# A change to a kernel

A Trainium2 kernel in raw Bass. Each change is traced through the code before it is run; then its result is given, and at the end why.

## The inputs

From the reference program:

~~~python
D_MODEL = 1024
BATCH = 1
SEQ = 512
DEPTH = 2
SSM_WIDTH = D_MODEL // 4
MLSTM_WIDTH = D_MODEL // 4
NSA_WIDTH = D_MODEL // 2
D_MIX = SSM_WIDTH + MLSTM_WIDTH + NSA_WIDTH
SSM_GROUP = 16
SSM_GROUPS = SSM_WIDTH // SSM_GROUP
SSM_STATE = 64
DT_MIN = 1e-3
DT_MAX = 1e-1
MLSTM_HEADS = 4
MLSTM_HEAD_DIM = MLSTM_WIDTH // MLSTM_HEADS
MLSTM_CHUNK = 128
MLSTM_CONV = 4
NSA_HEAD_DIM = 64
NSA_HEADS = NSA_WIDTH // NSA_HEAD_DIM
NSA_KV_GROUPS = 2
NSA_KV_WIDTH = NSA_KV_GROUPS * NSA_HEAD_DIM
CMP_BLOCK = 32
CMP_STRIDE = 16
CMP_HIDDEN = 256
SEL_BLOCK = 64
SEL_TOPN = 8
WINDOW = 256
Q_BLOCK = 128
FORCE_SCORE = 1e4
NEG_INF = -1e30
ROPE_THETA = 500000.0
ROPE_DIMS = NSA_HEAD_DIM // 4
D_FF = 4 * D_MODEL
EPS = 1e-6
D_IN = SSM_WIDTH + 4 * MLSTM_WIDTH + 2 * MLSTM_HEADS + NSA_WIDTH + 6 * NSA_KV_WIDTH + 3 * NSA_HEADS
kernel_name = 'hybrid_s5_mlstm_nsa_sandwich'
F32 = jnp.float32
~~~

The reference program's inputs, by name, type and shape:

~~~text
x: float32 [1, 512, 1024]
positions: int32 [1, 512]
ln_mix_pre: float32 [2, 1024]
ln_mix_post: float32 [2, 1024]
ln_mlp_pre: float32 [2, 1024]
ln_mlp_post: float32 [2, 1024]
w_in: float32 [2, 1024, 2592]
w_out: float32 [2, 1024, 1024]
ssm_lambda_re: float32 [2, 16, 64]
ssm_lambda_im: float32 [2, 16, 64]
ssm_b_re: float32 [2, 16, 64, 16]
ssm_b_im: float32 [2, 16, 64, 16]
ssm_c_re: float32 [2, 16, 16, 64]
ssm_c_im: float32 [2, 16, 16, 64]
ssm_d: float32 [2, 256]
ssm_log_dt: float32 [2, 16]
ssm_w_glu: float32 [2, 256, 256]
mlstm_conv: float32 [2, 4, 512]
mlstm_b_i: float32 [2, 4]
mlstm_b_f: float32 [2, 4]
cmp_pe_k: float32 [2, 32, 64]
cmp_w1_k: float32 [2, 2048, 256]
cmp_w2_k: float32 [2, 256, 64]
cmp_pe_v: float32 [2, 32, 64]
cmp_w1_v: float32 [2, 2048, 256]
cmp_w2_v: float32 [2, 256, 64]
gn_ssm: float32 [2, 256]
gn_mlstm: float32 [2, 256]
gn_nsa: float32 [2, 512]
mlp_w1: float32 [2, 1024, 4096]
mlp_w2: float32 [2, 4096, 1024]
~~~

## The kernel

This version passes the check below. Parts that the changes do not touch are left out, as marked.

~~~python
from contextlib import ExitStack
import concourse.bass as bass
from concourse import mybir
F32 = mybir.dt.float32
F32R = mybir.dt.float32r
I32 = mybir.dt.int32
ALU = mybir.AluOpType
ACT = mybir.ActivationFunctionType
AX = mybir.AxisListType.X
P = 128
DEPTH, D, T = 2, 1024, 512
NT = T // P
KD = D // P
SSM, MLS, NSA = D // 4, D // 4, D // 2
NG, GH, NP_ = 16, 16, 64
NJ = NG * NP_ // P
L = P
MH, HD, KCONV = 4, 64, 4
NH, NGR = NSA // HD, 2
R = NH // NGR
CB, CS_, CHID = 32, 16, 256
NCMP = T // CS_ - CB // CS_ + 1
WIN = 256
FF = 4 * D
EPS = 1e-6
NEG = -2.0 ** 99
THETA, ROT = 500000.0, HD // 8
D_IN = SSM + 4 * MLS + 2 * MH + NSA + 6 * NGR * HD + 3 * NH
ZF = SSM + 2 * MLS
ZT = D_IN - ZF
ZV, ZO, ZI, ZFG, ZQ = 0, MLS, 2 * MLS, 2 * MLS + MH, 2 * MLS + 2 * MH
ZKC = ZQ + NSA
GW = NGR * HD
ZVC, ZKS, ZVS, ZKW, ZVW = (ZKC + n * GW for n in range(1, 6))
ZG = ZKC + 6 * GW
R_PRE, R_MLP, R_GN, R_D, R_CONV = 0, 8, 16, 24, 26
R_PEK, R_PEV = R_CONV + 4 * KCONV, R_CONV + 4 * KCONV + CB // 2
R_LR = R_PEV + CB // 2
R_LI = R_LR + NJ
R_DT = 96
NROW = R_DT + NJ
TWO_PI = 6.283185307179586
# ... lines 43 to 45 left out
ROUND = 1.5 * 2.0 ** 23
ROUND13 = 1.5 * 2.0 ** 10
PI_IN = 3.1415925
NRAW, NSPLIT = 6, 4
(S_DT, S_X, S_MAG, S_TH, S_R, S_ABS, S_SIN, S_COS, S_ARE, S_AIM, S_DEN, S_RDEN, S_E, S_GRE, S_GIM, S_RHI, S_RLO,
 S_IRE, S_IIM, S_T0, S_T1, S_T2, S_T3) = range(23)
N_ROWS, N_PARAMS = 12, 9
COMPRESSED, SELECTED, WINDOW = range(3)
def key_tiles(i):
    return ([(SELECTED, n) for n in range(i + 1)] + [(WINDOW, n) for n in range(max(0, i - WIN // P), i + 1)]
            + [(COMPRESSED, 0)])
def reduce_angle(dve, link, out, angle, whole):
    link(dve.tensor_scalar(whole, angle, 1.0 / TWO_PI, ROUND, ALU.mult, ALU.add))
    link(dve.tensor_scalar(whole, whole, ROUND, None, ALU.subtract))
    for c in (C1, C2, C3):
        link(dve.scalar_tensor_tensor(out, whole, -c, angle, ALU.mult, ALU.add))
        angle = out
    link(dve.tensor_scalar(out, out, PI_IN, -PI_IN, ALU.min, ALU.max))
def absolute(dve, out, x):
    return dve.scalar_tensor_tensor(out, x, -1.0, x, ALU.mult, ALU.max)
def low(dve, g, fl, fh, sq_t, s):
    dve.wait_ge(s["f_hi"], g + 1)
    dve.tensor_tensor(fl[:, g % 16], sq_t[:, g % 2], fh[:, g % 16].bitcast(F32), ALU.subtract).then_inc(s["f_lo"], 1)
def weight_units(t, layer):
    units = []
    cols = [(0, 512), (512, ZF)] + [(ZF + a, min(ZF + a + 512, D_IN)) for a in range(0, ZT, 512)]
# ... lines 72 to 91 left out
def build(nc, t, out):
    ctx = ExitStack()
    with ctx:
        at = [nc.sbuf_base]
        place = {}
        def over(name, shape, under, dt=F32):
            return nc.alloc_sbuf_tensor_at(name, shape, dt, offset=place[under])
        def sb(name, shape, dt=F32):
            place[name] = at[0]
            size = 4
            for n in shape[1:]:
                size *= n
            size = (size + 31) // 32 * 32
            tensor = nc.alloc_sbuf_tensor_at(name, shape, dt, offset=at[0])
            at[0] += size
            return tensor
        at[0] = (at[0] + 31) // 32 * 32
        h = sb("h", [P, NT, D])
        xh = sb("xh", [P, KD, T], F32R)
        xl = sb("xl", [P, KD, T], F32R)
        raw = sb("raw", [P, NRAW, 512])
        wh = sb("wh", [P, NSPLIT, 512], F32R)
        wl = sb("wl", [P, NSPLIT, 512], F32R)
        fbuf = sb("fbuf", [P, NT, D])
        gpost = sb("gpost", [P, 2, D])
        junk = over("junk", [P, D], "xl")
        ident = sb("ident", [P, P])
        mask = sb("mask", [P, 512])
        wmask = sb("wmask", [P, 384])
        cmask = sb("cmask", [P, NT, 32])
        cvalid = sb("cvalid", [P, 1])
        nident = sb("nident", [P, P])
# ... lines 124 to 134 left out
        stepi = sb("stepi", [P, L + 1], I32)
        consts = sb("consts", [P, 2])
        posi = sb("posi", [P, NT], I32)
        posf = sb("posf", [P, NT])
        cosr = sb("cosr", [P, NT, ROT])
        sinr = sb("sinr", [P, NT, ROT])
        prow = sb("prow", [NROW, P])
        pcol = sb("pcol", [P, NROW])
        dt8 = sb("dt8", [NROW, 2])
        gateb = sb("gateb", [MH, 2])
        wglu = sb("wglu", [P, 2, SSM])
        w2c = sb("w2c", [P, 2, 2, HD])
        bnat = sb("bnat", [P, 2, NJ, GH])
        cnat = sb("cnat", [P, 2, 2, NP_])
        stat = sb("stat", [P, 4, NT])
# ... lines 150 to 226 left out
        ps = [ctx.enter_context(nc.psum_tensor(f"ps{n}", [P, 512], F32)) for n in range(8)]
        def sems(text):
            made = {name: ctx.enter_context(nc.semaphore(name)) for name in text.split()}
            numbers = [x.num for x in made.values()]
            assert numbers == list(range(numbers[0], numbers[0] + len(numbers)))
            return made, range(numbers[0], numbers[0] + len(numbers))
        once, _ = sems("x_landed x_squared pool_made rope_ready rope_trig setup_steps stored")
        s, layer_sems = sems("""
            rows_landed params_landed raw_landed0 raw_landed1 raw_landed2 raw_landed3 raw_landed4 raw_landed5
            w_hi w_lo w_used whole_used evacuated f_sum f_gain
            act_steps dve_steps cols_turned cols_ready ssq msq rms normed turned x_hi x_lo h_new
            f_relu f_sq f_hi f_lo
            gains_landed bank_done bank_out s5_dt s5_ang s5_trig s5_phase s5_table s5_nat s5_natT s5_mats s5_bu s5_rot s5_x s5_y
            s5_ypre s5_gelu s5_glu s5_sig s5_sq s5_ms s5_rt s5_done
            m_pad conv_steps m_conv m_conv_k m_qk m_gateT m_fx m_ln m_rows m_exp m_colT m_bc m_cols m_arg m_w m_s m_p m_kT m_kw
            m_va n_va m_chunk m_state m_nu m_so m_out
            n_rope n_qa n_qT n_q n_ql n_kT n_kh n_k n_flat n_hid n_kcT n_kch n_kc n_gate
# ... lines 244 to 246 left out
        def chain(engine, semaphore):
            count = [0]
            def link(instruction):
                count[0] += 1
                instruction.then_inc(semaphore, 1)
                engine.wait_ge(semaphore, count[0])
            return link
        wmaskT_f = over("wmaskT_f", [P, 3, P], "z")
        cmaskT_f = over("cmaskT_f", [P, NT, P], "su")
        with nc.Block() as block:
            @block.sync
            def _(sp):
                sp.dma_start(h[:], t["x"][0].rearrange("(i p) d -> p i d", p=P)).then_inc(once["x_landed"], 16)
                sp.dma_start(posi[:], t["positions"][0].rearrange("(i p) -> p i", p=P),
                             allow_slow_non_contiguous=True).then_inc(once["x_landed"], 16)
                sp.wait_ge(once["x_landed"], 32)
            @block.gpsimd
            def _(pool):
                link = chain(pool, once["pool_made"])
                def keep_where(tile, pattern, base, mult, fill, op=ALU.is_ge):
                    link(pool.affine_select(out=tile, in_=tile, pattern=pattern, base=base,
                                            channel_multiplier=mult, compare_op=op, fill=fill))
                for tile, value in ((ident, 0.0), (mask, 0.0), (wmask, 0.0), (cmask, 0.0), (cvalid, 1.0), (nident, 0.0),
                                    (maskT, 0.0), (bones, 1.0 / GH), (sel, 0.0), (sel2, 0.0), (keep, 1.0),
                                    (prow, 0.0), (wmaskT_f, 0.0), (cmaskT_f, 0.0)):
                    link(pool.memset(tile[:], value))
                link(pool.memset(consts[:, 0:1], TWO_PI / 4))
                link(pool.memset(consts[:, 1:2], EPS))
                for n in range(ROT):
                    link(pool.memset(small[:, 0, n:n + 1], THETA ** (-2.0 * n / (2 * ROT))))
                keep_where(ident[:], [[-1, P]], 0, 1, 1.0, ALU.not_equal)
                keep_where(mask[:, 384:512], [[-1, P]], 0, 1, NEG)
                keep_where(wmask[:, 256:384], [[-1, P]], 0, 1, NEG)
                keep_where(wmask[:, 0:128], [[1, P]], -1, -1, NEG)
                keep_where(cmask[:], [[P, NT], [-CS_, 32]], 1 - CB, 1, NEG)
                keep_where(cvalid[:], [[0, 1]], 1 - CB, 1, 0.0)
                keep_where(nident[:], [[-1, P]], 0, 1, -1.0, ALU.not_equal)
                keep_where(wmaskT_f[:, 0], [[-1, P]], -1, 1, NEG)
                keep_where(wmaskT_f[:, 2], [[1, P]], 0, -1, NEG)
                keep_where(cmaskT_f[:], [[P, NT], [1, P]], 1 - CB, -CS_, NEG)
                keep_where(cmaskT_f[:], [[0, NT], [0, P]], NCMP - 1, -1, NEG)
                keep_where(maskT[:], [[1, P]], 0, -1, NEG)
                keep_where(bones[:].rearrange("p (b c) -> p b c", c=GH), [[-GH, P // GH], [0, GH]], 0, 1, 0.0)
                keep_where(bones[:].rearrange("p (b c) -> p b c", c=GH), [[GH, P // GH], [0, GH]], GH - 1, -1, 0.0)
                keep_where(sel[:], [[-1, MH], [0, P]], 0, 1, 1.0, ALU.not_equal)
                keep_where(sel2[:].rearrange("k a (b c) -> k a b c", b=2), [[-2, 2], [-1, 2], [0, HD]], 0, 1, 1.0,
                           ALU.not_equal)
                keep_where(keep[:].rearrange("k (a b) -> k a b", b=L), [[0, NT], [1, L]], 0, 0, 0.0, ALU.not_equal)
                link(pool.iota(stepi[:], [[1, L + 1]], base=0, channel_multiplier=0))
            N_POOL = 14 + 2 + ROT + 17 + 1
            @block.vector
            def _(dve):
                link = chain(dve, once["setup_steps"])
                dve.wait_ge(once["pool_made"], N_POOL)
                link(dve.tensor_copy(steps[:], stepi[:]))
                for parity in range(2):
                    link(dve.tensor_reduce(par[:, parity:parity + 1], bones[:, GH * parity:P:2 * GH], AX, ALU.add))
                link(dve.tensor_scalar(par[:, 0:2], par[:, 0:2], float(GH), None, ALU.mult))
                link(dve.tensor_scalar(par[:, 2:4], par[:, 0:2], -1.0, None, ALU.mult))
                link(dve.tensor_copy(identr[:], ident[:]))
                link(dve.tensor_scalar(onesr[:], ident[:], 0.0, 1.0, ALU.mult, ALU.add))
                link(dve.tensor_copy(wmaskT[:], wmaskT_f[:]))
                link(dve.tensor_copy(cmaskT[:], cmaskT_f[:]))
                dve.wait_ge(once["x_landed"], 32)
                link(dve.tensor_copy(posf[:], posi[:]))
                link(dve.tensor_tensor(sinr[:], posf[:].unsqueeze(2).to_broadcast([P, NT, ROT]),
                                       small[:, 0:1, :].to_broadcast([P, NT, ROT]), ALU.mult))
                reduce_angle(dve, link, sinr[:], sinr[:], cosr[:])
                absolute(dve, cosr[:], sinr[:]).then_inc(once["rope_ready"], 1)
            @block.scalar
            def _(act):
                act.wait_ge(once["rope_ready"], 1)
                act.activation(cosr[:], cosr[:], ACT.Sin, bias=consts[:, 0:1], scale=-1.0).then_inc(once["rope_trig"], 1)
                act.activation(sinr[:], sinr[:], ACT.Sin).then_inc(once["rope_trig"], 1)
                act.wait_ge(once["rope_trig"], 2)
                act.wait_ge(once["x_landed"], 32)
                for i in range(NT):
                    act.activation(junk[:], h[:, i], ACT.Square, accum_out=stat[:, 0, i:i + 1]).then_inc(once["x_squared"], 1)
                    act.wait_ge(once["x_squared"], i + 1)
        with nc.Fori(0, DEPTH) as layer:
            with nc.Block() as block:
# ... lines 328 to 331 left out
                N_SPLIT = len(splits)
                def unit_tile(n, ring=None):
                    return raw[:, n % NRAW, 0:units[n][2]]
                def landed(engine, n):
                    engine.wait_ge(raw_landed[n % NRAW], 16 * (n // NRAW + 1))
                blocks = []
                first = 0
# ... lines 339 to 348 left out
                B_IN, B_OUT = 0, 6
                in_banks = [4, 2, 4, 4, 4, 4]
                B_UP, B_DOWN = (8, 14), (12, 18)
                N_IN = 6 * KD
# ... lines 353 to 355 left out
                LAG = 3
# ... lines 357 to 366 left out
                N_VA = 4 + 1 + 2 * NT + 2
                @block.sync
                def _(sp):
                    def load(tile, src, slow=False, landed="params_landed"):
                        params.append(sp.dma_start(tile, src, allow_slow_non_contiguous=slow).then_inc(s[landed], 16))
                    def load_unit(n):
                        src, kind, width = units[n]
                        tile = unit_tile(n)
                        if kind == "whole":
                            tile = tile.rearrange("p (j c) -> p j c", j=2)
                        sp.dma_start(tile, src).then_inc(raw_landed[n % NRAW], 16)
                    params = []
                    load_unit(0)
                    for row, src in (
                        (R_PRE, t["ln_mix_pre"][layer].rearrange("(k p) -> k p", p=P)),
                        (R_MLP, t["ln_mlp_pre"][layer].rearrange("(k p) -> k p", p=P)),
                        (R_GN, t["gn_ssm"][layer].rearrange("(k p) -> k p", p=P)),
                        (R_GN + 2, t["gn_mlstm"][layer].rearrange("(k p) -> k p", p=P)),
                        (R_GN + 4, t["gn_nsa"][layer].rearrange("(k p) -> k p", p=P)),
                        (R_D, t["ssm_d"][layer].rearrange("(k p) -> k p", p=P)),
                        (R_CONV, t["mlstm_conv"][layer].rearrange("k (c p) -> (k c) p", p=P)),
                        (R_PEK, t["cmp_pe_k"][layer].rearrange("(j q) d -> j (q d)", q=2)),
                        (R_PEV, t["cmp_pe_v"][layer].rearrange("(j q) d -> j (q d)", q=2)),
                        (R_LR, t["ssm_lambda_re"][layer].rearrange("(j g) p -> j (g p)", g=2)),
                        (R_LI, t["ssm_lambda_im"][layer].rearrange("(j g) p -> j (g p)", g=2)),
                    ):
                        load(prow[row:row + src.shape[0], :], src, landed="rows_landed")
                    load(dt8[R_DT:R_DT + NJ, :], t["ssm_log_dt"][layer].rearrange("(j g) -> j g", g=2), True, "rows_landed")
                    for n in range(1, NRAW):
                        load_unit(n)
                    load(bnat[:, 0], t["ssm_b_re"][layer].rearrange("(j g) p h -> (g p) j h", g=2))
                    load(bnat[:, 1], t["ssm_b_im"][layer].rearrange("(j g) p h -> (g p) j h", g=2))
                    load(cnat[:, 0], t["ssm_c_re"][layer].rearrange("(c g) h p -> (g h) c p", c=2))
                    load(cnat[:, 1], t["ssm_c_im"][layer].rearrange("(c g) h p -> (g h) c p", c=2))
                    load(gateb[:, 0:1], t["mlstm_b_i"][layer].unsqueeze(1), True)
                    load(gateb[:, 1:2], t["mlstm_b_f"][layer].unsqueeze(1), True)
                    load(wglu[:], t["ssm_w_glu"][layer].rearrange("(c p) n -> p c n", p=P))
                    load(w2c[:, 0], t["cmp_w2_k"][layer].rearrange("(c p) n -> p c n", p=P))
                    load(w2c[:, 1], t["cmp_w2_v"][layer].rearrange("(c p) n -> p c n", p=P))
                    assert len(params) == N_ROWS + N_PARAMS
                    for n in range(NRAW, len(units)):
                        before = n - NRAW
                        sp.wait_ge(s["w_lo" if units[before][1] == "split" else "whole_used"], order[before] + 1)
                        if n == N_IN:
                            sp.wait_ge(s["s5_bu"], NJ)
                            for a, gains in enumerate(("ln_mix_post", "ln_mlp_post")):
                                sp.dma_start(gpost[:, a], t[gains][layer].partition_broadcast(P)).then_inc(s["gains_landed"], 16)
                        load_unit(n)
                @block.gpsimd
                def _(pool):
                    def split_low(k):
                        pool.wait_ge(s["w_hi"], k + 1)
                        n = splits[k]
                        width = units[n][2]
                        pool.tensor_tensor(wl[:, k % NSPLIT, 0:width], unit_tile(n), wh[:, k % NSPLIT, 0:width].bitcast(F32),
                                           ALU.subtract).then_inc(s["w_lo"], 1)
# ... lines 423 to 459 left out
                    def diagonals(v):
                        slot = v % 2
                        pool.wait_ge(s["n_max"], R * (v + 1))
                        if v >= 2:
                            pool.wait_ge(s["n_shifted"], att_end[v - 2])
                        for kind in (COMPRESSED, WINDOW):
                            shift = am[:, v % 4].rearrange("p (r k) -> p k r", k=3)[:, kind].unsqueeze(2)
                            pool.tensor_tensor(diag[:, slot, kind], nident[:].unsqueeze(1).to_broadcast([P, R, P]),
                                               shift.to_broadcast([P, R, P]), ALU.mult).then_inc(s["n_diag_rest"], 1)
                    def summed(v):
                        i, g = tile_of[v], v % NGR
                        to = ytok[:, i, MLS + g * R * HD:MLS + (g + 1) * R * HD].rearrange("p (r d) -> p r d", r=R)
                        pool.wait_ge(s["n_o"], v + 1)
                        pool.tensor_tensor(to, prod[:, v % 2, :, 0], prod[:, v % 2, :, 1], ALU.add).then_inc(s["n_y"], 1)
                        pool.wait_ge(s["n_y"], 2 * v + 1)
                        pool.tensor_tensor(to, to, prod[:, v % 2, :, 2], ALU.add).then_inc(s["n_y"], 1)
# ... lines 476 to 486 left out
                    for half in range(2):
                        for i in range(NT):
                            piece = fbuf[:, i, 512 * half:512 * half + 512]
                            pool.wait_ge(s["ssq"], 3 * NT + NT * half + i + 1)
                            pool.tensor_tensor(piece, piece, gpost[:, 1, 512 * half:512 * half + 512],
                                               ALU.mult).then_inc(s["f_gain"], 1)
                @block.scalar
                def _(act):
                    link = chain(act, s["act_steps"])
                    def split_high(k):
                        n = splits[k]
                        width = units[n][2]
                        landed(act, n)
                        if k >= NSPLIT:
                            act.wait_ge(s["w_used"], k - NSPLIT + 1)
                        act.activation(wh[:, k % NSPLIT, 0:width], unit_tile(n), ACT.Copy).then_inc(s["w_hi"], 1)
                    def splits_for(block_numbers, evacuate, hooks=(), done=0):
                        start = blocks[block_numbers[0]][0]
# ... lines 505 to 516 left out
                    def product_done(engine, b):
                        engine.wait_ge(s["w_used"], blocks[b][0] + blocks[b][1])
                    squared = [0]
                    def square(src, into, squares=junk):
                        if squared[0]:
                            act.wait_ge(s["ssq"], squared[0])
                        act.activation(squares[:, 0:src.shape[-1]], src, ACT.Square, accum_out=into).then_inc(s["ssq"], 1)
                        squared[0] += 1
                    def root(n):
                        act.wait_ge(s["msq"], n + 1)
                        act.activation(stat[:, 2, :], stat[:, 1, :], ACT.Sqrt).then_inc(s["rms"], 1)
                    def stream_squares(before):
                        for i in range(NT):
                            act.wait_ge(s["h_new"], before + i + 1)
                            square(h[:, i], stat[:, 0, i:i + 1])
                    def turned_high(first, gains, count0):
                        for k in range(KD):
                            act.wait_ge(s["turned"], first + k + 1)
                            act.activation(xh[:, k], ps[k][:], ACT.Identity, scale=pcol[:, gains + k:gains + k + 1]).then_inc(
                                s["x_hi"], 1)
# ... lines 537 to 551 left out
                    def take_half(b):
                        product_done(act, b)
                        for i in range(NT):
                            last = act.activation(fbuf[:, i, 512 * (b % 2):512 * (b % 2) + 512], ps[4 * (b % 2) + i][:], ACT.Copy)
                        last.then_inc(s["evacuated"], 1)
                    def s5_dt():
                        act.activation(small[:, S_DT], pcol[:, R_DT:R_DT + NJ], ACT.Exp).then_inc(s["s5_dt"], 1)
                    def s5_trig():
                        act.wait_ge(s["s5_ang"], 1)
                        act.activation(small[:, S_MAG], small[:, S_X], ACT.Exp)
                        act.activation(small[:, S_SIN], small[:, S_R], ACT.Sin)
                        act.activation(small[:, S_COS], small[:, S_ABS], ACT.Sin, bias=consts[:, 0:1], scale=-1.0).then_inc(
                            s["s5_trig"], 1)
                    def s5_tables():
                        act.wait_ge(s["s5_phase"], 2)
                        act.activation(stab[:], tred[:], ACT.Sin).then_inc(s["s5_table"], 1)
                        act.activation(ctab[:], tang[:], ACT.Sin, bias=consts[:, 0:1], scale=-1.0).then_inc(s["s5_table"], 1)
# ... lines 569 to 622 left out
                    def head_squares(v):
                        act.wait_ge(s["n_y"], 2 * (v + 1))
                        act.activation(gsq[:, tile_of[v]], ytok[:, tile_of[v]], ACT.Square).then_inc(s["g_sq"], 1)
# ... lines 626 to 638 left out
                    for k in range(2):
                        act.activation(xh[:, k], su[:, k], ACT.Copy).then_inc(s["x_hi"], 1)
                    for k in range(2, KD):
                        act.wait_ge(s["turned"], KD + k - 1)
                        act.activation(xh[:, k], ps[k][:], ACT.Identity, scale=pcol[:, R_GN + k:R_GN + k + 1]).then_inc(
                            s["x_hi"], 1)
                    def take_out(b):
                        product_done(act, b)
                        half = b - B_OUT
                        for i in range(NT):
                            square(ps[4 * (b % 2) + i][:], stat[:, 3 * half, i:i + 1], junkz)
                        if half == 1:
                            root(1)
                            stream_squares(0)
                            root(2)
                            turned_high(2 * KD - 2, R_MLP, 0)
                    def take_down(b):
                        half = b - B_DOWN[1]
                        for i in range(NT):
                            act.wait_ge(s["f_sum"], NT * half + i + 1)
                            square(fbuf[:, i, 512 * half:512 * half + 512], stat[:, 3 * half, i:i + 1])
                        if half == 1:
                            root(3)
                    def take_up(part):
                        def take(b):
                            product_done(act, b)
                            for n in range(4):
                                f = 4 * (b - B_UP[part]) + n
                                g = 16 * part + f
                                if g >= 2:
                                    act.wait_ge(s["f_sq"], g - 1)
                                act.activation(act_t[:, g % 2], ps[4 * (b % 2) + n][:], ACT.Relu).then_inc(s["f_relu"], 1)
                                if g >= 1 and f >= 1:
                                    high(g - 1)
                            if b == B_UP[part] + 3:
                                high(16 * part + 15)
                        return take
                    def high(g):
                        act.wait_ge(s["f_sq"], g + 1)
                        if g == 16:
                            product_done(act, B_DOWN[0] + 1)
                        act.activation(fh[:, g % 16], sq_t[:, g % 2], ACT.Copy).then_inc(s["f_hi"], 1)
                    def take(b):
                        if b < B_UP[0]:
                            take_out(b)
                        elif b < B_DOWN[0]:
                            take_up(0)(b)
                        elif b < B_UP[1]:
                            take_half(b)
                        elif b < B_DOWN[1]:
                            take_up(1)(b)
                        else:
                            take_down(b)
                    splits_for(range(B_OUT, len(blocks)), take, done=NSPLIT - 1)
                    stream_squares(NT)
                    act.wait_ge(s["ssq"], squared[0])
                @block.vector
                def _(dve):
                    link = chain(dve, s["dve_steps"])
                    def tt(out_, a, b, op):
                        return dve.tensor_tensor(out_, a, b, op)
                    SQUARES = (0, 2 * NT, 3 * NT, 5 * NT)
                    def root_mean(n):
                        if n:
                            dve.wait_ge(s["ssq"], SQUARES[n])
                        if n % 2:
                            link(tt(stat[:, 0, :], stat[:, 0, :], stat[:, 3, :], ALU.add))
                        dve.tensor_scalar(stat[:, 1, :], stat[:, 0, :], 1.0 / D, EPS, ALU.mult, ALU.add).then_inc(s["msq"], 1)
                        dve.wait_ge(s["rms"], n + 1)
                        link(dve.reciprocal(stat[:, 1, :], stat[:, 2, :]))
                    def pre_norm(n):
                        root_mean(n)
                        for i in range(NT):
                            dve.tensor_scalar(fbuf[:, i], h[:, i], stat[:, 1, i:i + 1], None, ALU.mult).then_inc(s["normed"], 1)
                    def turned_low(first, gains):
                        for k in range(KD):
                            dve.wait_ge(s["x_hi"], first + k + 1)
                            dve.scalar_tensor_tensor(xl[:, k], ps[k][:], pcol[:, gains + k:gains + k + 1], xh[:, k].bitcast(F32),
                                                     ALU.mult, ALU.subtract).then_inc(s["x_lo"], 1)
                    def post_norm(n, which):
                        root_mean(n)
                        for i in range(NT):
                            if which:
                                dve.wait_ge(s["f_gain"], NT + i + 1)
                            dve.scalar_tensor_tensor(h[:, i], fbuf[:, i], stat[:, 1, i:i + 1], h[:, i], ALU.mult,
                                                     ALU.add).then_inc(s["h_new"], 1)
                    def sm_(n):
                        return small[:, n]
                    pre_norm(0)
                    dve.wait_ge(s["rows_landed"], 16 * N_ROWS)
                    dve.tensor_copy(prow[R_DT:R_DT + NJ, :].rearrange("j (g p) -> j g p", g=2),
                                    dt8[R_DT:R_DT + NJ, :].unsqueeze(2).to_broadcast([NJ, 2, NP_])).then_inc(s["cols_turned"], 1)
                    dve.wait_ge(s["cols_turned"], 2)
                    dve.tensor_copy(pcol[:], ps[7][:, 0:NROW]).then_inc(s["cols_ready"], 1)
                    dve.wait_ge(s["cols_ready"], 1)
                    turned_low(0, R_PRE)
                    lr, li = pcol[:, R_LR:R_LR + NJ], pcol[:, R_LI:R_LI + NJ]
                    dve.wait_ge(s["s5_dt"], 1)
                    link(tt(sm_(S_X), lr, sm_(S_DT), ALU.mult))
                    link(tt(sm_(S_TH), li, sm_(S_DT), ALU.mult))
# ... lines 739 to 760 left out
                    for out_, (a, b), op in ((S_GRE, (lr, li), ALU.add), (S_GIM, (li, lr), ALU.subtract)):
# ... lines 762 to 764 left out
                        link(tt(sm_(out_), sm_(S_T0), sm_(S_RDEN), ALU.mult))
                    dve.wait_ge(s["params_landed"], 16 * N_PARAMS)
                    link(dve.memset(bd[:], 0.0))
                    wide = [P, NJ, GH]
# ... lines 769 to 796 left out
                    def by_chunk(ap):
                        return ap.rearrange("p (c l) -> p c l", c=NT)
                    def cos_sin(j):
                        return (ctab[:, j, 0:L].unsqueeze(1).to_broadcast(chunked),
                                stab[:, j, 0:L].unsqueeze(1).to_broadcast(chunked))
# ... lines 802 to 840 left out
                    def rope(x, heads):
                        shape = [P, NT, heads, ROT]
                        size = NT * heads * ROT
                        ts = [rtmp[:, n, 0:size].rearrange("p (i a c) -> p i a c", i=NT, a=heads) for n in range(4)]
                        cos_, sin_ = (v[:].unsqueeze(2).to_broadcast(shape) for v in (cosr, sinr))
                        x1, x2 = x[:, :, :, 0:ROT], x[:, :, :, ROT:2 * ROT]
                        tt(ts[0], x1, cos_, ALU.mult)
                        tt(ts[1], x2, sin_, ALU.mult)
                        tt(ts[2], x2, cos_, ALU.mult)
                        link(tt(ts[3], x1, sin_, ALU.mult))
                        tt(x1, ts[0], ts[1], ALU.subtract)
                        return tt(x2, ts[2], ts[3], ALU.add)
# ... lines 853 to 994 left out
                    def diagonals(v):
                        slot = v % 2
                        if v >= 2:
                            dve.wait_ge(s["n_shifted"], att_end[v - 2])
                        dve.wait_ge(s["n_max"], R * (v + 1))
                        shift = am[:, v % 4].rearrange("p (r k) -> p k r", k=3)[:, SELECTED].unsqueeze(2)
                        tt(diag[:, slot, SELECTED], nident[:].unsqueeze(1).to_broadcast([P, R, P]),
                           shift.to_broadcast([P, R, P]), ALU.mult).then_inc(s["n_diag"], 1)
# ... lines 1003 to 1039 left out
                    for i in tile_of[::NGR]:
                        yt = ytok[:, i].rearrange("p (n d) -> p n d", d=HD)
                        tt(yt, yt, gst[:, 2, i].unsqueeze(2).to_broadcast([P, heads, HD]), ALU.mult).then_inc(s["g_y"], 1)
                    for k in range(2):
                        dve.wait_ge(s["x_hi"], KD + k + 1)
                        tt(xl[:, k], su[:, k], xh[:, k].bitcast(F32), ALU.subtract).then_inc(s["x_lo"], 1)
                    for k in range(2, KD):
                        dve.wait_ge(s["x_hi"], KD + k + 1)
                        dve.scalar_tensor_tensor(xl[:, k], ps[k][:], pcol[:, R_GN + k:R_GN + k + 1], xh[:, k].bitcast(F32),
                                                 ALU.mult, ALU.subtract).then_inc(s["x_lo"], 1)
                    dve.wait_ge(s["gains_landed"], 32)
                    for half in range(2):
                        b = B_OUT + half
                        for i in range(NT):
                            dve.wait_ge(s["ssq"], NT * half + i + 1)
                            cols = slice(512 * half, 512 * half + 512)
                            last = tt(fbuf[:, i, cols], ps[4 * (b % 2) + i][:], gpost[:, 0, cols], ALU.mult)
                    link(last)
                    post_norm(1, 0)
                    dve.wait_ge(s["h_new"], NT)
                    pre_norm(2)
                    turned_low(2 * KD, R_MLP)
# ... lines 1062 to 1080 left out
                def _(pe):
                    def product(b, inputs=None, between=()):
                        first, deep, on_features, width = blocks[b]
                        group = 4 * (b % 2) if b >= B_OUT else 0
                        between = dict(between)
                        def bank_free(k, n):
                            if 0 < b < B_OUT and k == 0:
                                pe.wait_ge(s["bank_out"], sum(in_banks[:b - 1]) + min(n, in_banks[b - 1] - 1) + 1)
                        def bank_done(k, n, last):
                            if b < B_OUT and k == deep - 1 and n < in_banks[b] - 1:
                                last.then_inc(s["bank_done"], 1)
# ... lines 1092 to 1111 left out
                                        last = pe.matmul(ps[group + i][:, 0:width], x[:, k, rows_], w[:, slot, 0:width],
                                                         start=k == 0 and m == 0, stop=k == deep - 1 and m == 2)
                                    bank_done(k, i, last)
                            last.then_inc(s["w_used"], 1)
                            if k in between:
                                between[k]()
                    def turn(src, bank, count, ready, before, order=range(NT), before_last=None):
                        early = count - 1 if before_last else count
                        for n, i in enumerate(order):
                            if before_last and n == NT - 1:
                                before_last[0]()
                            pe.wait_ge(s[ready], before + n + 1)
                            for k in range(early):
                                last = pe.transpose(ps[bank + k][:, i * P:(i + 1) * P], src[:, i, k * P:(k + 1) * P], ident[:])
                                if n == NT - 1:
                                    last.then_inc(s["turned"], 1)
                        if before_last:
                            before_last[1]()
                            k = count - 1
                            for i in order:
                                last = pe.transpose(ps[bank + k][:, i * P:(i + 1) * P], src[:, i, k * P:(k + 1) * P], ident[:])
                            last.then_inc(s["turned"], 1)
                    def turn_rows():
                        pe.wait_ge(s["cols_turned"], 1)
                        pe.transpose(ps[7][:, 0:NROW], prow[:], ident[0:NROW, 0:NROW]).then_inc(s["cols_turned"], 1)
                    def rows_out():
                        pe.wait_ge(s["cols_ready"], 1)
                    turn(fbuf, 0, KD, "normed", 0, before_last=(turn_rows, rows_out))
                    def s5_turn():
                        pe.wait_ge(s["x_lo"], KD)
                        pe.wait_ge(s["s5_nat"], 1)
                        for n in range(4):
                            last = pe.transpose(ps[4][:, n * P:(n + 1) * P],
                                                bd[:, n // 2, 4 * (n % 2):4 * (n % 2) + 4].rearrange("p j c -> p (j c)"),
                                                ident[:])
                        last.then_inc(s["s5_natT"], 1)
                        for n in range(4):
                            last = pe.transpose(ps[5][:, n * P:(n + 1) * P], cb[:, n // 2, n % 2], ident[:])
                        last.then_inc(s["s5_natT"], 1)
                    def s5_input(j):
                        def run():
                            if j == 0:
                                pe.wait_ge(s["s5_mats"], 1)
                            if j >= 2:
                                pe.wait_ge(s["s5_rot"], j - 1)
                            rows_ = slice(32 * (j % 4), 32 * (j % 4) + 32)
                            for part in range(2):
                                mat = slice(2 * part + j // 4, 2 * part + j // 4 + 1)
                                for m, (w, x) in enumerate(((bT, suh), (bT, sul), (bTl, suh))):
                                    last = pe.matmul(ps[4 + 2 * (j % 2) + part][:], w[rows_, mat.start], x[rows_, j // 4],
                                                     start=m == 0, stop=m == 2)
                            last.then_inc(s["s5_bu"], 1)
# ... lines 1164 to 1181 left out
                    last.then_inc(s["m_gateT"], 1)
                    def keys_turned(bank, a):
                        for i in range(NT):
                            last = pe.transpose(ps[bank][:, i * P:(i + 1) * P], z[:, i, a:a + GW], ident[:])
                        last.then_inc(s["n_kT"], 1)
# ... lines 1187 to 1194 left out
                    for m in range(2):
                        pe.wait_ge(s["s5_sq"], m + 1)
                        pe.matmul(ps[4 + m][:], bones[:], tmp[:, m], start=True, stop=True).then_inc(s["s5_ms"], 1)
                    pe.wait_ge(s["s5_sig"], 2)
                    pe.wait_ge(s["n_flat"], 2)
                    for k, n in enumerate(wholes):
                        kv, j0 = k // (len(wholes) // 2), 2 * (k % (len(wholes) // 2))
                        pe.wait_ge(raw_landed[n % NRAW], 16 * (n // NRAW + 1))
                        for jj in range(2):
                            for c in range(2):
# ... lines 1205 to 1221 left out
                    for head in range(MH):
                        pe.matmul(ps[4 + head][:], sel[:, head], rows[:, 4], start=True, stop=True).then_inc(s["m_bc"], 1)
                    pe.wait_ge(s["m_qk"], 4)
                    for n in range(2):
# ... lines 1226 to 1280 left out
                    def scores(v, r):
                        i, g = tile_of[v], v % NGR
                        n_win = min(i + 1, WIN // P + 1)
                        bank = 0 if v else 2 * r
                        if v:
                            pe.wait_ge(s["n_max"], R * v + r)
                        q = qh[:, r, i * P:(i + 1) * P]
                        pe.matmul(ps[bank][:, 0:(i + 1) * P], q, ksh[:, 0, g, 0:(i + 1) * P], start=True, stop=True)
                        pe.matmul(ps[bank + 1][:, 0:n_win * P], q, ksh[:, 1, g, (i + 1 - n_win) * P:(i + 1) * P], start=True,
                                  stop=True)
                        pe.matmul(ps[bank + 1][:, 384:384 + 32], q, kch[:, g, 0:32], start=True, stop=True).then_inc(
                            s["n_score"], 1)
# ... lines 1293 to 1322 left out
                    def values(n):
                        v, kind, tile = att[n]
                        g = v % NGR
                        pe.wait_ge(s["n_exp"], n + 1)
                        first = n == 0 or att[n - 1][0] != v
                        if first and v:
                            pe.wait_ge(s["n_o"], v)
                        final = n + 1 == att_end[v]
                        val = vca[:, g] if kind == COMPRESSED else vsw[:, kind - SELECTED, tile, g]
                        for r in range(R):
                            col = (3 * (r % 2) + kind) * (HD + 1)
                            last = pe.matmul(ps[6 + r // 2][:, col:col + HD + 1], pT[:, n % 4, r], val,
                                             start=first and r % 2 == 0, stop=final and r % 2 == 1,
                                             skip_group_check=True)
                        last.then_inc(s["n_av"], 1)
# ... lines 1338 to 1370 left out
            def _(sp):
                sp.dma_start(out[0].rearrange("(i p) d -> p i d", p=P), h[:]).then_inc(once["stored"], 16)
                sp.wait_ge(once["stored"], 16)
def kernel(**inputs):
# ... lines 1375 to 1379 left out
    for name, value in inputs.items():
        a = np.ascontiguousarray(value)
        arrays[f"in_{name}"] = a
        tensors[name] = nc.dram_tensor(f"in_{name}", a.shape, mybir.dt.from_np(a.dtype), kind="ExternalInput").ap()
    out = nc.dram_tensor("out", (1, T, D), F32, kind="ExternalOutput").ap()
# ... lines 1385 to 1388 left out
~~~

## The check

Each version is built for the chip and then run in the instruction-level simulator with its race detector on. The run must end, and the outputs must be finite and agree with the reference within bounds. A version can fail by a data race, a semaphore race, a deadlock, NaN or inf, wrong values, a read of memory that it has not written, or a refusal by the build. The simulator fills memory that was never written with NaN and refuses most reads of bytes that still belong to an earlier tile.

## Change 1, to the kernel above

~~~diff
--- before.py
+++ after.py
@@ -49,7 +49,7 @@
 NRAW, NSPLIT = 6, 4
 (S_DT, S_X, S_MAG, S_TH, S_R, S_ABS, S_SIN, S_COS, S_ARE, S_AIM, S_DEN, S_RDEN, S_E, S_GRE, S_GIM, S_RHI, S_RLO,
  S_IRE, S_IIM, S_T0, S_T1, S_T2, S_T3) = range(23)
-N_ROWS, N_PARAMS = 12, 9
+N_PARAMS = 9
 COMPRESSED, SELECTED, WINDOW = range(3)
 def key_tiles(i):
     return ([(SELECTED, n) for n in range(i + 1)] + [(WINDOW, n) for n in range(max(0, i - WIN // P), i + 1)]
@@ -138,9 +138,8 @@
         posf = sb("posf", [P, NT])
         cosr = sb("cosr", [P, NT, ROT])
         sinr = sb("sinr", [P, NT, ROT])
-        prow = sb("prow", [NROW, P])
         pcol = sb("pcol", [P, NROW])
-        dt8 = sb("dt8", [NROW, 2])
+        pcols = sb("pcols", [P, DEPTH, NROW])
         gateb = sb("gateb", [MH, 2])
         wglu = sb("wglu", [P, 2, SSM])
         w2c = sb("w2c", [P, 2, 2, HD])
@@ -230,11 +229,11 @@
             numbers = [x.num for x in made.values()]
             assert numbers == list(range(numbers[0], numbers[0] + len(numbers)))
             return made, range(numbers[0], numbers[0] + len(numbers))
-        once, _ = sems("x_landed x_squared pool_made rope_ready rope_trig setup_steps stored")
+        once, _ = sems("x_landed rows_landed rows_ready rows_turned x_squared pool_made rope_ready rope_trig setup_steps stored")
         s, layer_sems = sems("""
-            rows_landed params_landed raw_landed0 raw_landed1 raw_landed2 raw_landed3 raw_landed4 raw_landed5
+            params_landed raw_landed0 raw_landed1 raw_landed2 raw_landed3 raw_landed4 raw_landed5
             w_hi w_lo w_used whole_used evacuated f_sum f_gain
-            act_steps dve_steps cols_turned cols_ready ssq msq rms normed turned x_hi x_lo h_new
+            act_steps dve_steps cols_ready ssq msq rms normed turned x_hi x_lo h_new
             f_relu f_sq f_hi f_lo
             gains_landed bank_done bank_out s5_dt s5_ang s5_trig s5_phase s5_table s5_nat s5_natT s5_mats s5_bu s5_rot s5_x s5_y
             s5_ypre s5_gelu s5_glu s5_sig s5_sq s5_ms s5_rt s5_done
@@ -251,6 +250,8 @@
                 instruction.then_inc(semaphore, 1)
                 engine.wait_ge(semaphore, count[0])
             return link
+        prow = over("prow", [NROW, DEPTH, P], "xh")
+        dt8 = over("dt8", [NROW, DEPTH, 2], "wh")
         wmaskT_f = over("wmaskT_f", [P, 3, P], "z")
         cmaskT_f = over("cmaskT_f", [P, NT, P], "su")
         with nc.Block() as block:
@@ -259,6 +260,25 @@
                 sp.dma_start(h[:], t["x"][0].rearrange("(i p) d -> p i d", p=P)).then_inc(once["x_landed"], 16)
                 sp.dma_start(posi[:], t["positions"][0].rearrange("(i p) -> p i", p=P),
                              allow_slow_non_contiguous=True).then_inc(once["x_landed"], 16)
+                sp.wait_ge(once["pool_made"], 1)
+                for row, src in (
+                    (R_PRE, t["ln_mix_pre"].rearrange("l (k p) -> k l p", p=P)),
+                    (R_MLP, t["ln_mlp_pre"].rearrange("l (k p) -> k l p", p=P)),
+                    (R_GN, t["gn_ssm"].rearrange("l (k p) -> k l p", p=P)),
+                    (R_GN + 2, t["gn_mlstm"].rearrange("l (k p) -> k l p", p=P)),
+                    (R_GN + 4, t["gn_nsa"].rearrange("l (k p) -> k l p", p=P)),
+                    (R_D, t["ssm_d"].rearrange("l (k p) -> k l p", p=P)),
+                    (R_PEK, t["cmp_pe_k"].rearrange("l (j q) d -> j l (q d)", q=2)),
+                    (R_PEV, t["cmp_pe_v"].rearrange("l (j q) d -> j l (q d)", q=2)),
+                    (R_LR, t["ssm_lambda_re"].rearrange("l (j g) p -> j l (g p)", g=2)),
+                    (R_LI, t["ssm_lambda_im"].rearrange("l (j g) p -> j l (g p)", g=2)),
+                ):
+                    sp.dma_start(prow[row:row + src.shape[0], :, :], src).then_inc(once["rows_landed"], 16)
+                for one in range(DEPTH):
+                    conv = t["mlstm_conv"][one].rearrange("k (c p) -> (k c) p", p=P)
+                    sp.dma_start(prow[R_CONV:R_CONV + conv.shape[0], one, :], conv).then_inc(once["rows_landed"], 16)
+                sp.dma_start(dt8[R_DT:R_DT + NJ, :, :], t["ssm_log_dt"].rearrange("l (j g) -> j l g", g=2),
+                             allow_slow_non_contiguous=True).then_inc(once["rows_landed"], 16)
                 sp.wait_ge(once["x_landed"], 32)
             @block.gpsimd
             def _(pool):
@@ -266,9 +286,9 @@
                 def keep_where(tile, pattern, base, mult, fill, op=ALU.is_ge):
                     link(pool.affine_select(out=tile, in_=tile, pattern=pattern, base=base,
                                             channel_multiplier=mult, compare_op=op, fill=fill))
-                for tile, value in ((ident, 0.0), (mask, 0.0), (wmask, 0.0), (cmask, 0.0), (cvalid, 1.0), (nident, 0.0),
+                for tile, value in ((prow, 0.0), (ident, 0.0), (mask, 0.0), (wmask, 0.0), (cmask, 0.0), (cvalid, 1.0), (nident, 0.0),
                                     (maskT, 0.0), (bones, 1.0 / GH), (sel, 0.0), (sel2, 0.0), (keep, 1.0),
-                                    (prow, 0.0), (wmaskT_f, 0.0), (cmaskT_f, 0.0)):
+                                    (wmaskT_f, 0.0), (cmaskT_f, 0.0)):
                     link(pool.memset(tile[:], value))
                 link(pool.memset(consts[:, 0:1], TWO_PI / 4))
                 link(pool.memset(consts[:, 1:2], EPS))
@@ -313,6 +333,18 @@
                                        small[:, 0:1, :].to_broadcast([P, NT, ROT]), ALU.mult))
                 reduce_angle(dve, link, sinr[:], sinr[:], cosr[:])
                 absolute(dve, cosr[:], sinr[:]).then_inc(once["rope_ready"], 1)
+                dve.wait_ge(once["rows_landed"], 16 * (11 + DEPTH))
+                dve.tensor_copy(prow[R_DT:R_DT + NJ, :, :].rearrange("j l (g p) -> j l g p", g=2),
+                                dt8[R_DT:R_DT + NJ, :, :].unsqueeze(3).to_broadcast([NJ, DEPTH, 2, NP_])).then_inc(
+                    once["rows_ready"], 1)
+                dve.wait_ge(once["rows_turned"], 1)
+                link(dve.tensor_copy(pcols[:], ps[7][:, 0:DEPTH * NROW].rearrange("p (l n) -> p l n", l=DEPTH)))
+            @block.tensor
+            def _(pe):
+                pe.wait_ge(once["rows_ready"], 1)
+                for one in range(DEPTH):
+                    last = pe.transpose(ps[7][:, one * NROW:(one + 1) * NROW], prow[:, one], ident[0:NROW, 0:NROW])
+                last.then_inc(once["rows_turned"], 1)
             @block.scalar
             def _(act):
                 act.wait_ge(once["rope_ready"], 1)
@@ -376,24 +408,6 @@
                             tile = tile.rearrange("p (j c) -> p j c", j=2)
                         sp.dma_start(tile, src).then_inc(raw_landed[n % NRAW], 16)
                     params = []
-                    load_unit(0)
-                    for row, src in (
-                        (R_PRE, t["ln_mix_pre"][layer].rearrange("(k p) -> k p", p=P)),
-                        (R_MLP, t["ln_mlp_pre"][layer].rearrange("(k p) -> k p", p=P)),
-                        (R_GN, t["gn_ssm"][layer].rearrange("(k p) -> k p", p=P)),
-                        (R_GN + 2, t["gn_mlstm"][layer].rearrange("(k p) -> k p", p=P)),
-                        (R_GN + 4, t["gn_nsa"][layer].rearrange("(k p) -> k p", p=P)),
-                        (R_D, t["ssm_d"][layer].rearrange("(k p) -> k p", p=P)),
-                        (R_CONV, t["mlstm_conv"][layer].rearrange("k (c p) -> (k c) p", p=P)),
-                        (R_PEK, t["cmp_pe_k"][layer].rearrange("(j q) d -> j (q d)", q=2)),
-                        (R_PEV, t["cmp_pe_v"][layer].rearrange("(j q) d -> j (q d)", q=2)),
-                        (R_LR, t["ssm_lambda_re"][layer].rearrange("(j g) p -> j (g p)", g=2)),
-                        (R_LI, t["ssm_lambda_im"][layer].rearrange("(j g) p -> j (g p)", g=2)),
-                    ):
-                        load(prow[row:row + src.shape[0], :], src, landed="rows_landed")
-                    load(dt8[R_DT:R_DT + NJ, :], t["ssm_log_dt"][layer].rearrange("(j g) -> j g", g=2), True, "rows_landed")
-                    for n in range(1, NRAW):
-                        load_unit(n)
                     load(bnat[:, 0], t["ssm_b_re"][layer].rearrange("(j g) p h -> (g p) j h", g=2))
                     load(bnat[:, 1], t["ssm_b_im"][layer].rearrange("(j g) p h -> (g p) j h", g=2))
                     load(cnat[:, 0], t["ssm_c_re"][layer].rearrange("(c g) h p -> (g h) c p", c=2))
@@ -403,7 +417,7 @@
                     load(wglu[:], t["ssm_w_glu"][layer].rearrange("(c p) n -> p c n", p=P))
                     load(w2c[:, 0], t["cmp_w2_k"][layer].rearrange("(c p) n -> p c n", p=P))
                     load(w2c[:, 1], t["cmp_w2_v"][layer].rearrange("(c p) n -> p c n", p=P))
-                    assert len(params) == N_ROWS + N_PARAMS
+                    assert len(params) == N_PARAMS
                     for n in range(NRAW, len(units)):
                         before = n - NRAW
                         sp.wait_ge(s["w_lo" if units[before][1] == "split" else "whole_used"], order[before] + 1)
@@ -724,12 +738,8 @@
                                                      ALU.add).then_inc(s["h_new"], 1)
                     def sm_(n):
                         return small[:, n]
+                    dve.tensor_copy(pcol[:], pcols[:, layer]).then_inc(s["cols_ready"], 1)
                     pre_norm(0)
-                    dve.wait_ge(s["rows_landed"], 16 * N_ROWS)
-                    dve.tensor_copy(prow[R_DT:R_DT + NJ, :].rearrange("j (g p) -> j g p", g=2),
-                                    dt8[R_DT:R_DT + NJ, :].unsqueeze(2).to_broadcast([NJ, 2, NP_])).then_inc(s["cols_turned"], 1)
-                    dve.wait_ge(s["cols_turned"], 2)
-                    dve.tensor_copy(pcol[:], ps[7][:, 0:NROW]).then_inc(s["cols_ready"], 1)
                     dve.wait_ge(s["cols_ready"], 1)
                     turned_low(0, R_PRE)
                     lr, li = pcol[:, R_LR:R_LR + NJ], pcol[:, R_LI:R_LI + NJ]
@@ -1115,28 +1125,14 @@
                             last.then_inc(s["w_used"], 1)
                             if k in between:
                                 between[k]()
-                    def turn(src, bank, count, ready, before, order=range(NT), before_last=None):
-                        early = count - 1 if before_last else count
+                    def turn(src, bank, count, ready, before, order=range(NT)):
                         for n, i in enumerate(order):
-                            if before_last and n == NT - 1:
-                                before_last[0]()
                             pe.wait_ge(s[ready], before + n + 1)
-                            for k in range(early):
+                            for k in range(count):
                                 last = pe.transpose(ps[bank + k][:, i * P:(i + 1) * P], src[:, i, k * P:(k + 1) * P], ident[:])
                                 if n == NT - 1:
                                     last.then_inc(s["turned"], 1)
-                        if before_last:
-                            before_last[1]()
-                            k = count - 1
-                            for i in order:
-                                last = pe.transpose(ps[bank + k][:, i * P:(i + 1) * P], src[:, i, k * P:(k + 1) * P], ident[:])
-                            last.then_inc(s["turned"], 1)
-                    def turn_rows():
-                        pe.wait_ge(s["cols_turned"], 1)
-                        pe.transpose(ps[7][:, 0:NROW], prow[:], ident[0:NROW, 0:NROW]).then_inc(s["cols_turned"], 1)
-                    def rows_out():
-                        pe.wait_ge(s["cols_ready"], 1)
-                    turn(fbuf, 0, KD, "normed", 0, before_last=(turn_rows, rows_out))
+                    turn(fbuf, 0, KD, "normed", 0)
                     def s5_turn():
                         pe.wait_ge(s["x_lo"], KD)
                         pe.wait_ge(s["s5_nat"], 1)
~~~

### Trace

**1. The hunks.**
- `N_ROWS` is dropped; `N_PARAMS = 9` stays.
- `prow` and `dt8` leave the `sb` list; `pcols` [P, DEPTH, NROW] is new.
- `rows_landed` moves to `once`; `rows_ready` and `rows_turned` are new; `cols_turned` is gone.
- `prow` [NROW, 2, 128] lies over `xh`; `dt8` [NROW, 2, 2] lies over `wh`.
- Setup SP: a wait on `pool_made` ≥ 1, ten row DMAs, DEPTH conv DMAs, one `dt8` DMA, all on `rows_landed`.
- Pool: the memset of `prow` moves to the front.
- Setup DVE: waits `rows_landed`, broadcasts `dt8` into `prow`, waits `rows_turned`, copies `ps[7]` to `pcols`. A new PE part transposes both layers into `ps[7]`.
- Layer SP: removes `load_unit(0)`, the row loads, the `dt8` load and `for n in range(1, NRAW): load_unit(n)`.
- The assert becomes `len(params) == N_PARAMS`.
- Layer DVE: `pcol` is copied from `pcols[:, layer]` before `pre_norm(0)`.
- Layer PE: `turn` loses `before_last`, `turn_rows`, `rows_out`.

**2. Shapes, space and build checks.** R_CONV = 26, R_PEK = 42, R_PEV = 58, R_LR = 74, NJ = 8, R_LI = 82, R_DT = 96, NROW = 104. `prow` takes 2·128·4 = 1024 bytes a partition of the 16384 of `xh`; `dt8` takes 16 bytes of the 8192 of `wh`. `pcols` adds 832 bytes, against 512 + 32 freed: net 288. The PSUM columns are 0:104 and 104:208, inside the 512 of bank 7. `ln_mix_pre` as "k l p" is [8, 2, 128] and fits `prow[0:8, :, :]`; conv is [16, 128], rows 26:42. Nine `load` calls remain, so the assert holds. `pcols[:, layer]` indexes SBUF with the loop register on a free dimension; the Trainium skill ("SBUF — State Buffer") says a register-held start address escapes the alignment check; 416·layer bytes is a multiple of 4, so it is aligned anyway. Whether the builder lowers it is not printed.

**3. Memset against the row DMAs.** Could a DMA land in `prow` before the memset ends? `link(pool.memset(prow[:], 0.0))` is now the first increment of `pool_made`, and `sp.wait_ge(once["pool_made"], 1)` precedes the row DMAs. That orders them. The tuple still has 14 tiles, so `N_POOL = 14 + 2 + ROT + 17 + 1` is unchanged. Rows 90:96, which no DMA fills, hold zeros from the memset.

**4. `rows_landed`.** 10 + 2 + 1 = 13 DMAs give 208. The wait is `16 * (11 + DEPTH)` = 208, the full total, so only all landings meet it. The DMAs write disjoint rows, or disjoint `one` slices. The copy reads `dt8[96:104]`, all written, and writes `prow[96:104]` after DVE's own wait on `pool_made` ≥ `N_POOL`.

**5. The setup transposes.** PE waits `rows_ready` ≥ 1, raised by the DVE copy on completion, after DVE saw 208 and `N_POOL`; so `prow` and `ident` are complete. `rows_turned` rides on the last transpose; the Trainium skill ("PSUM — Partial Sum Buffer") states that matmuls start and complete in program order. The second transpose clears the bank's bits, not the data of columns 0:104. DVE reads `ps[7]` only after `rows_turned` ≥ 1, and `link` holds DVE until `pcols` is written. ACT touches no PSUM in setup, and `junk` lies over `xl`, not `xh`. No conflict here.

**6. `pcol` in the layer.** DVE writes it first and waits `cols_ready` ≥ 1 before `turned_low`. ACT reads it in `turned_high` after `s["turned"]`. Before the change PE's `rows_out` held only the last bank. Now `turned` follows `normed`, raised by later DVE instructions, and ACT's own wait on `cols_ready`, if any, is in lines left out. `root_mean(0)` has `link(dve.reciprocal(...))` between the copy and `normed`. Whether the detector counts that as ordering the copy is not shown by the printed lines; a possible race, not a certain one. `turn` now fills banks 0 to 7 with 8 increments of `turned` at n = 3, the same total as 7 + 1 before.

**7. What the removed SP block carried.** Besides the row loads, the minus lines hold `load_unit(0)` and `for n in range(1, NRAW): load_unit(n)`. No plus line in any hunk calls `load_unit` or increments `raw_landed`; SP's setup additions load only `prow` and `dt8`. The layer SP body is printed whole, from `params = []` to `load_unit(n)`. After the change its only call is inside `for n in range(NRAW, len(units))`, so units 0 to 5 are never loaded.

**8. The SP loop by hand.** First trip n = 6: `before` = 0. SP runs `sp.wait_ge(s["w_lo" ...], order[0] + 1)`, or `whole_used` for a whole unit. `weight_units` and `order` are partly left out; `N_IN = 6 * KD` and `cols` starting at `(0, 512)` fit unit 0 being an input-projection unit, and both kinds are followed below. No `raw_landed` increment precedes this wait.
- Split kind: `w_lo` is raised in `split_low(k)` after `pool.wait_ge(s["w_hi"], k + 1)`. `w_hi` is raised in `split_high(k)` after `landed(act, n)`, which waits `raw_landed[n % NRAW]` ≥ `16 * (n // NRAW + 1)` ≥ 16.
- Whole kind: PE reads the unit after `pe.wait_ge(raw_landed[n % NRAW], 16 * (n // NRAW + 1))`, again ≥ 16.

All six `raw_landed` semaphores stand at 0. Their only printed incrementer is `load_unit`, behind SP's wait. The cycle closes: SP waits `w_lo`, Pool waits `w_hi`, ACT waits `raw_landed`, which only SP raises. Trips n = 7 onward are never reached. Even with n = 6 issued, slot 0 would read 16 where unit 6 needs 32, so the counts would stay one load short throughout.

**9. What runs before the stall.** SP issues its nine parameter loads (144 on `params_landed`). DVE copies `pcol`, runs `pre_norm(0)`; PE turns `fbuf`; `xh` lies over the bytes of `prow`, whose last reader finished in the setup block, before the `pcols` copy. `xh` is written under its own name before it is read. `raw` is never read unwritten, since every printed reader is behind `landed` or behind `w_hi`. PE's `product` then lacks its split weights and `w_used` stays 0.

**10. Weighing.** The setup additions close at steps 3 to 5. Step 6 leaves a possible unordered read of `pcol` by ACT, and step 2 a possible refusal of the register index; neither follows from printed lines. The missing loads of units 0 to 5 give a wait cycle among SP, Pool and ACT on every schedule in layer 0. The forecast is a deadlock.

Verdict before the run: it deadlocks (chance of passing: 3 in 100).

### Result

The version deadlocked.

~~~text
DeadlockException: Deadlock detected!
simulate(): machine quiescent with 32 timeline(s) still parked — deadlock:
  core 0 I-1534: parked on SemWait { wait: SyncWait { sync_type: semaphore, id: 117, ant_name: Some("w_hi"), wait_mode: sem_ge_imm, wait_value: Some(1), wait_reg: None }, receive_overhead_ns: 35 }
  core 0 I-2070: parked on SemWait { wait: SyncWait { sync_type: semaphore, id: 111, ant_name: Some("raw_landed0"), wait_mode: sem_ge_imm, wait_value: Some(16), wait_reg: None }, receive_overhead_ns: 8 }
[cut]
~~~

## Trying a fix

Steps 7 and 8 found it: I-1534 parked on `w_hi` ≥ 1 fits `split_low(0)`, and I-2070 on `raw_landed0` ≥ 16 fits `landed(act, 0)`; the rest is cut. The layer's SP part has to load units 0 to `NRAW - 1` again, before its first wait.

~~~diff
--- before.py
+++ after.py
@@ -409,4 +409,6 @@
                         sp.dma_start(tile, src).then_inc(raw_landed[n % NRAW], 16)
                     params = []
+                    for n in range(NRAW):
+                        load_unit(n)
                     load(bnat[:, 0], t["ssm_b_re"][layer].rearrange("(j g) p h -> (g p) j h", g=2))
                     load(bnat[:, 1], t["ssm_b_im"][layer].rearrange("(j g) p h -> (g p) j h", g=2))
~~~

Each `raw_landed` semaphore gets its first 16, so every slot's count is right again and the cycle opens. Six loads into distinct slots need no wait at a layer's start, as before the change. The hidden risk is ACT's read of `pcol`; but the passing kernel also raised `turned` for banks 0 to 6 without `cols_ready`, so a wait on `cols_ready` in ACT's left-out lines is likely. The register-indexed `pcols` was built already, though its values are untested. Chance of passing: 88 in 100.

The patched version passed the check.

The pass confirms that the six missing loads were the only fault the check meets; it was not run on a chip. The patch cures the fault: units 0 to 5 are loaded ahead of SP's first ring wait, and the hoisted row loads and setup transposes stay. It gives up nothing of the change. The forecast's wait on `cols_ready` in ACT's left-out lines is a guess; the pass fits it but does not show it.

## Why change 1 failed

The rule comes from the code: each unit needs its own `load_unit`, issued ahead of any SP wait that can pass only once that unit has been used. SP's first ring wait, at n = 6, needs unit 0 used, and the loop itself starts at unit `NRAW`, so units 0 to 5 have to be loaded outside it. Before the change, `load_unit(0)` and `for n in range(1, NRAW): load_unit(n)` supplied them. A chip would hang as well: the Trainium skill ("Debugging Trainium Hangs") names unsatisfiable semaphore waits as a cause of hangs.

The trace in hindsight. Steps 7 and 8 decided it, and they hold. Step 8 rested on the left-out `weight_units` and `order` and followed both kinds; the parked waits fit the split case. Step 2's doubt is settled: `pcols[:, layer]` builds, since the failing version reached the simulator. Step 6's doubt on ACT's read of `pcol` rested on left-out lines; the patched version keeps those lines and the detector raised nothing, which settles nothing about the chip.

To carry over. When a block of loads is hoisted out of a loop, list every call in the removed lines, and check that each wait those calls fed (here the prefill of a DMA ring) still gets its increment, issued ahead of any wait of the issuing engine that itself depends on that increment.
